# A change to a kernel

A Trainium2 kernel in Tile. Each change is traced through the code before it is run; then its result is given, and at the end why.

## The inputs

From the reference program:

~~~python
D_MODEL = 1024
BATCH = 1
SEQ = 256
DEPTH = 2
GRID_W = 64
CTX_LEN = 256
QBLOCK = 128
ROPE_THETA = 10000.0
NORM_EPS = 1e-6
N_MOD = 6
MIX_WIDTH = D_MODEL
HEAD_DIM = 64
GQA_HEADS = 8
GQA_KV_HEADS = 2
GQA_GROUP = GQA_HEADS // GQA_KV_HEADS
GQA_WIDTH = GQA_HEADS * HEAD_DIM
DIFF_HEADS = 4
DIFF_QK_DIM = HEAD_DIM // 2
DIFF_V_DIM = HEAD_DIM
DIFF_WIDTH = DIFF_HEADS * DIFF_V_DIM
MLA_HEADS = 4
MLA_Q_RANK = 192
MLA_KV_RANK = 128
MLA_NOPE_DIM = 64
MLA_ROPE_DIM = 32
MLA_V_DIM = 64
MLA_WIDTH = MLA_HEADS * MLA_V_DIM
IN_SPLITS = (GQA_HEADS * HEAD_DIM, GQA_KV_HEADS * HEAD_DIM, GQA_KV_HEADS * HEAD_DIM,
             DIFF_HEADS * 2 * DIFF_QK_DIM, DIFF_HEADS * 2 * DIFF_QK_DIM, DIFF_HEADS * DIFF_V_DIM,
             MLA_Q_RANK, MLA_KV_RANK, MLA_ROPE_DIM)
IN_WIDTH = sum(IN_SPLITS)
D_FF_DENSE = 2816
N_EXPERTS = 8
TOP_K = 2
D_FF_EXPERT = 1792
kernel_name = "hybrid_diffusion_prefix_block"
~~~

The reference program's inputs, by name, type and shape:

~~~text
x: float32 [1, 256, 1024]
c: float32 [1, 1024]
ctx: float32 [1, 256, 1024]
c_ctx: float32 [1024]
w_mod: float32 [2, 1024, 6144]
b_mod: float32 [2, 6144]
g_attn: float32 [2, 1024]
g_ffn: float32 [2, 1024]
w_in: float32 [2, 1024, 1888]
w_out: float32 [2, 1024, 1024]
gqa_gq: float32 [2, 64]
gqa_gk: float32 [2, 64]
diff_lq1: float32 [2, 32]
diff_lk1: float32 [2, 32]
diff_lq2: float32 [2, 32]
diff_lk2: float32 [2, 32]
diff_gsub: float32 [2, 64]
mla_gcq: float32 [2, 192]
mla_gckv: float32 [2, 128]
mla_wuq: float32 [2, 192, 384]
mla_wukv: float32 [2, 128, 512]
ffn_w_in: float32 [1, 1024, 5632]
ffn_w_out: float32 [1, 2816, 1024]
moe_router: float32 [1, 1024, 8]
moe_w_in: float32 [1, 8, 1024, 3584]
moe_w_out: float32 [1, 8, 1792, 1024]
g_final: float32 [1024]
~~~

## The kernel

This version passes the check below. Parts that the changes do not touch are left out, as marked.

~~~python
import math
from contextlib import ExitStack
import numpy as np
import concourse.bass as bass
import concourse.tile as tile
from concourse import mybir
F32 = mybir.dt.float32
F32R = mybir.dt.float32r
I32 = mybir.dt.int32
AF = mybir.ActivationFunctionType
ALU = mybir.AluOpType
AX = mybir.AxisListType
PSUM = bass.MemoryType.PSUM
P = 128
D = 1024
KC = D // P
NTOK = 512
SEQ = 256
GRID_W = 64
EPS = 1e-6
W_IN = 1888
FF = 2816
NE = 8
FE = 1792
C_ID = 0
C_TRI = 128
C_IOTA = 256
C_BLK = 384
C_SEL = C_BLK + 2
C_ONE = C_SEL + 6
C_DOWN = C_ONE + 2
C_R64 = C_DOWN + NE
C_R32 = C_R64 + 2 * 2 * 64
C_END = C_R32 + 2 * 2 * 32
# ... lines 35 to 49 left out
    rows = (t // GRID_W).astype(np.float32)
# ... lines 51 to 62 left out
class Net:
    def __init__(self, tc, a, out):
        self.tc, self.nc, self.a, self.out = tc, tc.nc, a, out
    def split(self, raw, hi, lo, scale=None):
        nc = self.nc
        if scale is None:
            nc.scalar.copy(out=hi, in_=raw)
            return nc.vector.tensor_tensor(out=lo, in0=raw, in1=hi.bitcast(F32), op=ALU.subtract)
        else:
            nc.scalar.activation(out=hi, in_=raw, func=AF.Copy, scale=scale)
            nc.vector.scalar_tensor_tensor(out=lo, in0=raw, scalar=scale, in1=hi.bitcast(F32),
                                           op0=ALU.mult, op1=ALU.subtract)
    def rstd(self, pool, ss, n):
        v = self.nc.vector
        m = ss.shape[1]
        y = pool.tile([P, 40], F32, tag="rsy", name="rsy")[:, 0:m]
        t = pool.tile([P, 40], F32, tag="rst", name="rst")[:, 0:m]
# ... lines 80 to 88 left out
    def mm3(self, out, ah, al, bh, bl, first, last):
        t = self.nc.tensor
        t.matmul(out, lhsT=ah, rhs=bh, start=first, stop=False)
        t.matmul(out, lhsT=ah, rhs=bl, start=False, stop=False)
        t.matmul(out, lhsT=al, rhs=bh, start=False, stop=last)
    def setup(self, sp):
        nc, a = self.nc, self.a
        cp = self.cp
        cc = sp.tile([16, P], F32, tag="cc", name="cc")
# ... lines 98 to 100 left out
        self.c = cp.tile([P, C_END], F32, tag="consts", name="consts")
        q.dma_start(self.c[:, 0:P], a["consts"][:, 0:P])
        self.ident = self.c[:, C_ID:C_ID + P]
        small = sp.tile([36, P], F32, tag="small", name="small")
# ... lines 105 to 109 left out
        bias = sp.tile([96, P], F32, tag="bias", name="bias")
        q.dma_start(bias, a["b_mod"].rearrange("l (k p) -> (l k) p", p=P))
        gcq = sp.tile([4, 96], F32, tag="gcq", name="gcq")
        q.dma_start(gcq, a["mla_gcq"].rearrange("l (k p) -> (l k) p", p=96))
        q.dma_start(self.c[:, P:C_END], a["consts"][:, P:C_END])
        self.cols = cp.tile([P, 148], F32, tag="cols", name="cols")
        self.sc = cp.tile([P, KC, 32], F32, tag="sc", name="sc")
        self.gcqc = cp.tile([96, 4], F32, tag="gcqc", name="gcqc")
        nc.gpsimd.memset(self.sc, 0.0)
        ps = self.ps.tile([P, 512], F32, tag="tr", name="ps_c")
# ... lines 120 to 122 left out
        ps = self.ps.tile([P, 512], F32, tag="tr", name="ps_small")
# ... lines 124 to 130 left out
    def setup_rows(self):
        nc, a = self.nc, self.a
        cp = self.cp
        q = nc.scalar
        self.gqk = cp.tile([P, 2, 2, 64], F32, tag="gqk", name="gqk")
        for j, n in enumerate(("gqa_gq", "gqa_gk")):
            q.dma_start(self.gqk[:, j], a[n].rearrange("l d -> (l d)")[None, :].to_broadcast([P, 128])
                        .rearrange("p (l d) -> p l d", l=2))
        self.bm = cp.tile([24, 512], F32, tag="bm", name="bm")
        q.dma_start(self.bm, a["b_mod"].rearrange("l (j n) -> (l j) n", n=512))
    def lambdas(self, sp):
        nc, cp, a = self.nc, self.cp, self.a
        lq = sp.tile([P, 4, 2, 32], F32, tag="lq", name="lq")
# ... lines 144 to 146 left out
        pr = sp.tile([P, 4, 32], F32, tag="lpr", name="lpr")
        nc.vector.tensor_tensor(out=pr[:, 0:2], in0=lq[:, 0], in1=lq[:, 1], op=ALU.mult)
        nc.vector.tensor_tensor(out=pr[:, 2:4], in0=lq[:, 2], in1=lq[:, 3], op=ALU.mult)
        ls = sp.tile([P, 4], F32, tag="lsum", name="lsum")
        nc.vector.tensor_reduce(out=ls, in_=pr, axis=AX.X, op=ALU.add)
        nc.scalar.activation(out=ls, in_=ls, func=AF.Exp)
        self.nlam = cp.tile([P, 2], F32, tag="nlam", name="nlam")
        self.gsub = cp.tile([P, 2], F32, tag="gsub", name="gsub")
# ... lines 155 to 159 left out
    def mod_gate(self, l, m):
# ... lines 161 to 163 left out
        acc = self.ps.tile([P, 512], F32, tag="mod", name=f"mod{l}{m}")
        for g in range(4):
            raw = self.rawp.tile([P, 2, D], F32, tag="raw", name=f"wm{l}{m}{g}")
# ... lines 167 to 175 left out
        self.gp[l, m] = cp.tile([P, 512], F32, tag=f"gp{m}", name=f"gp{l}{m}")
        nc.scalar.copy(out=self.gp[l, m], in_=acc)
    def product(self, acc, q, k, rhs, start, stop):
        self.nc.tensor.matmul(acc[32 * q:32 * q + 32, :], lhsT=self.sc[:, k, :], rhs=rhs, start=start, stop=stop,
                              tile_position=(0, 32 * q))
    def mod_half(self, l, m, half):
        nc, cp = self.nc, self.cp
        w = self.a["w_mod"][l].rearrange("(k p) n -> p k n", p=P)
        o = cp.tile([P, 4, 2], F32, tag=f"AB{m}{l}{half}", name=f"AB{l}{m}{half}")
        (self.B if m in (0, 3) else self.A)[l, m, half] = o
        acc = self.ps.tile([P, 512], F32, tag="mod" if self.modtag == "mod" or m else "pv", name=f"mod{l}{m}{half}")
        n0 = m * D + half * 512
        for g in range(2):
            raw = self.rawp.tile([P, 4, 512], F32, tag="raw", name=f"wm{l}{m}{half}{g}")
# ... lines 190 to 192 left out
        part = self.partp.tile([P, 512], F32, tag="part", name=f"part{l}{m}{half}")
        nc.scalar.copy(out=part, in_=acc)
        pc = self.ps.tile([P, 512], F32, tag=self.modtag, name=f"modc{l}{m}{half}")
# ... lines 196 to 198 left out
        def col(n):
            return self.cols[:, n + 4 * half:n + 4 * half + 4][:, :, None].to_broadcast([P, 4, 2])
# ... lines 201 to 204 left out
    def shift_scale(self, l, m, k, st):
        half, j = k // 4, k % 4
        return self.A[l, m + 1, half][:, j, 1 - st:2 - st], self.B[l, m, half][:, j, 1 - st:2 - st]
    def gate_rows(self, pool, l, m, st, bank=None):
        nc = self.nc
        t = pool.tile([P, D], F32, tag="gate", name=f"gate{l}{m}{st}")
        for half in range(2):
            ps = self.ps.tile([P, 512], F32, tag=bank or BANKS["gate"], name=f"gr{l}{m}{st}{half}")
            sel = self.c[:, C_SEL + 2 * half + 1 - st:C_SEL + 2 * half + 2 - st]
            nc.tensor.matmul(ps, lhsT=sel.to_broadcast([P, P]), rhs=self.gp[l, m], start=True, stop=True)
            nc.scalar.copy(out=t[:, half * 512:half * 512 + 512], in_=ps)
        return t
    def norms(self, pool, xs, name):
        nc = self.nc
        ss = pool.tile([P, len(xs)], F32, tag="nss", name=f"ss{name}")
        out = []
        for i, x in enumerate(xs):
            xn = pool.tile([P, D], F32, tag="xn", name=f"xn{name}{i}")
# ... lines 223 to 229 left out
    def norm_t(self, pre, xs, l, m, st, hh, hl, xn=None, ks=range(KC)):
# ... lines 231 to 233 left out
        for k0 in ks[::2]:
            ps = self.ps.tile([P, 512], F32, tag="tr", name=f"nt{n}{k0}")
            h = pre.tile([P, 512], F32, tag="hmod", name=f"hm{n}{k0}")
            for u in range(2):
# ... lines 238 to 241 left out
                A, B = self.shift_scale(l, m, k, st)
# ... lines 243 to 247 left out
    def h_wide(self, pool, name):
        out = []
        for t in ("hh", "hl"):
            x = pool.tile([P, KC, 256], F32R, tag=t, name=f"{t}{name}")
            out.append([x[:, k] for k in range(KC)])
        return out
    def h_tiles(self, pool, name):
        return [[pool.tile([P, 256], F32R, tag=f"{t}{k}", name=f"{t}{name}{k}") for k in range(KC)] for t in ("hh", "hl")]
    def project(self, l, h, c0, n, cs, dest):
# ... lines 257 to 260 left out
        wh, wl = [None] * KC, [None] * KC
        for k0 in range(0, KC, step):
            raw = self.rawp.tile([P, step, n], F32, tag="raw", name=f"wi{l}{c0}{cs[0]}{k0}")
            nc.sync.dma_start(raw, w[:, k0:k0 + step, c0:c0 + n])
            for j in range(0, step, half):
                th = self.wp.tile([P, half, n], F32R, tag="wh", name=f"wih{l}{c0}{cs[0]}{k0}{j}")
                tl = self.wp.tile([P, half, n], F32R, tag="wl", name=f"wil{l}{c0}{cs[0]}{k0}{j}")
# ... lines 268 to 270 left out
        for pair in (cs[i:i + 2] for i in range(0, len(cs), 2)):
            pss = [self.ps.tile([P, 512], F32, tag="mm", name=f"pj{l}{c0}{c}") for c in pair]
# ... lines 273 to 280 left out
    def rope(self, out, x, ct, st, heads, dim, t, tmp):
        v = self.nc.vector
        cb = ct[:, None, :].to_broadcast([P, heads, dim])
        sb = st[:, None, :].to_broadcast([P, heads, dim]).rearrange("p h (i two) -> p h i two", two=2)
        xs = x.rearrange("p h (i two) -> p h i two", two=2)
        ts = tmp.rearrange("p h (i two) -> p h i two", two=2)
        for j in range(2):
            v.tensor_tensor(out=ts[:, :, :, j], in0=xs[:, :, :, 1 - j], in1=sb[:, :, :, j], op=ALU.mult)
        v.tensor_tensor(out=t, in0=x, in1=cb, op=ALU.mult)
        v.tensor_tensor(out=out, in0=t, in1=tmp, op=ALU.add)
    def rope32(self, x, c, heads, name):
        t = self.pp.tile([P, 640], F32, tag="t2", name=f"r2{name}")[:, 0:32 * heads].rearrange("p (h d) -> p h d", d=32)
        tmp = self.pp.tile([P, 640], F32, tag="t1", name=f"r1{name}")[:, 0:32 * heads].rearrange("p (h d) -> p h d", d=32)
        ct = self.c[:, C_R32 + (c - 2) * 32:C_R32 + (c - 1) * 32]
        st = self.c[:, C_R32 + c * 32:C_R32 + (c + 1) * 32]
        self.rope(x, x, ct, st, heads, 32, t, tmp)
    def nat(self, kind, c, n):
        t = self.natp[c].tile([P, n], F32, tag=f"{kind}{c}", name=f"{kind}{self.l}{c}")
        self.n[kind, c] = t
        return t
    def gqa_kv(self, h, cs):
        for c in cs:
            self.nat("gkv", c, 256)
        self.project(self.l, h, 512, 256, cs, lambda c: [(0, 256, self.n["gkv", c])])
    def gqa_q(self, h, cs):
        for c in cs:
            self.nat("gq", c, 512)
        self.project(self.l, h, 0, 512, cs, lambda c: [(0, 512, self.n["gq", c])])
    def gqa_tables(self):
        nc = self.nc
        tab = self.pp.tile([P, 2, 2, 2, 64], F32, tag="tabg", name=f"tabg{self.l}", bufs=1)
# ... lines 312 to 322 left out
    def gqa_prep(self, cs, with_q, tab):
        nc, l = self.nc, self.l
        nh = 10 if with_q else 2
        ss = self.pp.tile([P, 20], F32, tag="gss", name=f"gss{l}{cs[0]}")
        for i, c in enumerate(cs):
            sq = self.pp.tile([P, 640], F32, tag="t1", name=f"gsq{l}{c}").rearrange("p (h d) -> p h d", d=64)
# ... lines 329 to 335 left out
        for i, c in enumerate(cs):
            for j, (kind, f, e) in enumerate((("gq", 0, nh - 2), ("gkv", nh - 2, nh))):
# ... lines 338 to 341 left out
                t = self.pp.tile([P, 640], F32, tag="t2", name=f"gt{l}{c}{j}")[:, 0:64 * n].rearrange("p (h d) -> p h d", d=64)
                if c >= 2:
                    tmp = self.pp.tile([P, 640], F32, tag="t1", name=f"gtm{l}{c}{j}")[:, 0:64 * n].rearrange("p (h d) -> p h d", d=64)
# ... lines 345 to 354 left out
    def diff_kv(self, h, cs):
        for c in cs:
            self.nat("dkv", c, 512)
        self.project(self.l, h, 1024, 512, cs, lambda c: [(0, 512, self.n["dkv", c])])
    def diff_q(self, h, cs):
        for c in cs:
            self.nat("dq", c, 256)
        self.project(self.l, h, 768, 256, cs, lambda c: [(0, 256, self.n["dq", c])])
    def diff_prep(self, cs):
        if cs[0] < 2:
            return
        for c in cs:
            self.rope32(self.n["dq", c].rearrange("p (h d) -> p h d", d=32), c, 8, f"dq{self.l}{c}")
            self.rope32(self.n["dkv", c][:, 0:256].rearrange("p (h d) -> p h d", d=32), c, 8, f"dk{self.l}{c}")
    def mla_weights(self, with_q):
        nc, l, a = self.nc, self.l, self.a
        uqh = uql = None
        if with_q:
            wuq = self.rawp.tile([P, 2, 384], F32, tag="raw", name=f"wuq{l}")
            nc.sync.dma_start(wuq[0:96], a["mla_wuq"][l].rearrange("(k p) n -> p k n", p=96))
            uqh = self.wp.tile([P, 2, 384], F32R, tag="wh", name=f"uqh{l}")
            uql = self.wp.tile([P, 2, 384], F32R, tag="wl", name=f"uql{l}")
            for k in range(2):
                self.split(wuq[0:96, k], uqh[0:96, k], uql[0:96, k], scale=self.gcqc[:, 2 * l + k:2 * l + k + 1])
        wukv = self.rawp.tile([P, 512], F32, tag="raw", name=f"wukv{l}")
        nc.sync.dma_start(wukv, a["mla_wukv"][l])
        ukh = self.wp.tile([P, 512], F32R, tag="wh", name=f"ukh{l}")
        ukl = self.wp.tile([P, 512], F32R, tag="wl", name=f"ukl{l}")
        self.split(wukv, ukh, ukl, scale=self.cols[:, 48 + l:49 + l])
        self.up = uqh, uql, ukh, ukl
    def mla_low(self, h, cs, with_q):
        for c in cs:
            self.n["mr", c] = self.pp.tile([P, 352], F32, tag=f"mr{c % 2 if self.l else c}", name=f"mr{self.l}{c}", bufs=1)
        f = 0 if with_q else 192
        self.project(self.l, h, 1536 + f, 352 - f, cs, lambda c: [(0, 352 - f, self.n["mr", c][:, f:352])])
    def mla_prep(self, cs, with_q):
# ... lines 391 to 393 left out
        for w, c0, n in ((0, 0, 192), (1, 192, 128)):
            if w == 0 and not with_q:
                continue
            ss = self.pp.tile([P, 2], F32, tag="mss", name=f"mss{l}{cs[0]}{w}")
            for i, c in enumerate(cs):
                x = self.n["mr", c][:, c0:c0 + n]
                t = self.pp.tile([P, 640], F32, tag="t1", name=f"msq{l}{c}{w}")
# ... lines 401 to 410 left out
        for i, c in enumerate(cs):
            sl = slice(i * P, (i + 1) * P)
            kr = self.n["mr", c][:, 320:352]
            if c >= 2:
                self.rope32(kr[:, None, :], c, 1, f"mk{l}{c}")
            ps = self.ps.tile([P, 512], F32, tag=BANKS["up", l], name=f"mkv{l}{c}")
            self.mm3(ps, ckh[:, sl], ckl[:, sl], ukh, ukl, True, True)
            pv = ps.rearrange("p (h d) -> p h d", d=128)
            kv = self.nat("mkv", c, 640)
            kn = kv[:, 0:384].rearrange("p (h d) -> p h d", d=96)
            nc.scalar.copy(out=kn[:, :, 0:64], in_=pv[:, :, 0:64])
            nc.scalar.copy(out=kv[:, 384:640].rearrange("p (h d) -> p h d", d=64), in_=pv[:, :, 64:128])
            nc.gpsimd.tensor_copy(out=kn[:, :, 64:96], in_=kr[:, None, :].to_broadcast([P, 4, 32]))
            if not with_q:
                continue
            ps = self.ps.tile([P, 512], F32, tag=BANKS["up", l], name=f"mq{l}{c}")
            for k in range(2):
                self.mm3(ps[:, 0:384], cq[k][0][0:96, sl], cq[k][1][0:96, sl], uqh[0:96, k], uql[0:96, k], k == 0, k == 1)
            q = self.nat("mq", c, 384)
            nc.scalar.copy(out=q, in_=ps[:, 0:384])
            if c >= 2:
                self.rope32(q.rearrange("p (h d) -> p h d", d=96)[:, :, 64:96], c, 4, f"mq{l}{c}")
    def operand(self, name, pool, tag, src, cs, width, scale=None):
        n = len(cs) * P
        ps = self.ps.tile([P, 512], F32, tag="tr", name=name)
        for i, c in enumerate(cs):
            self.nc.tensor.transpose(ps[0:width, i * P:(i + 1) * P], src(c), self.ident)
        h = pool.tile([P, n], F32R, tag=tag, name=name + "h")
        lo = pool.tile([P, n], F32R, tag=tag, name=name + "l")
        self.split(ps[0:width, 0:n], h[0:width], lo[0:width], scale=scale)
        return h, lo
    def score_fn(self, q, k, r0, n):
        rows = slice(r0, r0 + n)
        def sf(s, qi):
            sl = slice(qi * P, (qi + 1) * P)
            self.mm3(s, q[0][rows, sl], q[1][rows, sl], k[0][rows], k[1][rows], True, True)
        return sf
    def transposed(self, name, src, cs):
        ps = self.ps.tile([P, 512], F32, tag="tr", name=name)
        for i, c in enumerate(cs):
            self.nc.tensor.transpose(ps[:, i * P:(i + 1) * P], src(c), self.ident)
        return ps[:, 0:len(cs) * P]
    def gqa_keys(self, name, src, cs):
        nc = self.nc
        ps = self.transposed(name, src, cs)
        n = len(cs) * P
        hi = self.ap_.tile([P, 2, n], F32R, tag="kg", name=name + "h", bufs=1)
        lo = self.ap_.tile([P, n], F32R, tag="k2k", name=name + "l")
        for u in range(2):
            own = slice(64 * u, 64 * u + 64)
            nc.scalar.copy(out=hi[own, u], in_=ps[own])
            nc.vector.tensor_tensor(out=lo[own], in0=ps[own], in1=hi[own, u].bitcast(F32), op=ALU.subtract)
            nc.scalar.copy(out=hi[64 - 64 * u:128 - 64 * u, u], in_=ps[own])
        return hi, lo
    def gqa_queries(self, name, src, cs, scale):
        nc = self.nc
        ps = self.transposed(name, src, cs)
        q = self.ap_.tile([P, 2, len(cs) * P], F32R, tag="qg", name=name)
        for u in range(2):
            own = slice(64 * u, 64 * u + 64)
            nc.scalar.activation(out=q[own, u], in_=ps[own], func=AF.Copy, scale=scale)
            nc.vector.scalar_tensor_tensor(out=q[64 - 64 * u:128 - 64 * u, u], in0=ps[own], scalar=scale,
                                           in1=q[own, u].bitcast(F32), op0=ALU.mult, op1=ALU.subtract)
        return q
    def gqa_scores(self, q, k, u):
        own = slice(64 * u, 64 * u + 64)
        def sf(s, qi):
            sl = slice(qi * P, (qi + 1) * P)
            self.nc.tensor.matmul(s, lhsT=q[:, u, sl], rhs=k[0][:, u], start=True, stop=False)
            self.nc.tensor.matmul(s, lhsT=q[own, u, sl], rhs=k[1][own], start=False, stop=True)
        return sf
    def pairs(self, qcs, kcs):
        n, l = self.n, self.l
        g = {}
        def gqa(i):
            kv = i // 2
            if "k" not in g:
                g["k"] = self.gqa_keys(f"gk{l}", lambda c: n["gkv", c][:, 0:128], kcs)
            fns = []
            for u in range(2):
                j = (2 * i + u) % 4
                if j not in g:
                    g[j] = self.gqa_queries(f"gq{l}{j}", lambda c: n["gq", c][:, P * j:P * j + P], qcs, 64 ** -0.5)
                fns.append([self.gqa_scores(g[j], g["k"], kv)])
            v = [n["gkv", c][:, 128 + 64 * kv:192 + 64 * kv] for c in kcs]
            return fns, (v, v), None
        def diff(i):
            k = self.operand(f"dk{l}{i}", self.ap_, "k2k", lambda c: n["dkv", c][:, P * i:P * i + P], kcs, P)
            q = self.operand(f"dq{l}{i}", self.ap_, "q1k", lambda c: n["dq", c][:, P * i:P * i + P], qcs, P, 32 ** -0.5)
            fns = [[self.score_fn(q, k, 64 * u + 32 * j, 32) for j in range(2)] for u in range(2)]
            v = [[n["dkv", c][:, 256 + P * i + 64 * u:320 + P * i + 64 * u] for c in kcs] for u in range(2)]
            return fns, v, self.nlam[:, l:l + 1]
        def mla(i):
            fns = []
            for h in (2 * i, 2 * i + 1):
                k = self.operand(f"mk{l}{h}", self.ap_, "k2k", lambda c: n["mkv", c][:, 96 * h:96 * h + 96], kcs, 96)
                q = self.operand(f"mq{l}{h}", self.ap_, "q1k", lambda c: n["mq", c][:, 96 * h:96 * h + 96], qcs, 96, 96 ** -0.5)
                fns.append([self.score_fn(q, k, 0, 96)])
            v = [[n["mkv", c][:, 384 + P * i + 64 * u:448 + P * i + 64 * u] for c in kcs] for u in range(2)]
            return fns, v, None
        return [lambda i=i: gqa(i) for i in range(4)] + [lambda i=i: diff(i) for i in range(2)] + [lambda i=i: mla(i) for i in range(2)]
    def pair_steps(self, pairs, st, nk, oT):
        ready = {}
        def operands(i):
            ready[i] = pairs[i]()
        def attend(i):
            fns, v, comb = ready.pop(i)
            self.attend_pair(f"{self.l}{st}{i}", fns, nk, v, comb,
                             self.finish_diff if comb is not None else self.finish_plain, oT[i])
        steps = {f"O{i}": lambda i=i: operands(i) for i in range(8)}
        steps.update({f"A{i}": lambda i=i: attend(i) for i in range(8)})
        steps["E"] = self.finish_late
        return steps
    @staticmethod
    def follow(plan, steps):
        for step in plan.split():
            steps[step]()
    def attend_pair(self, name, score_fns, nk, vs, comb, finish, o):
# ... lines 529 to 532 left out
        acc = self.ps.tile([P, 512], F32, tag="pv", name=f"pv{name}")
        sums = self.ap_.tile([P, 2, 2], F32, tag="sm", name=f"sm{name}") if plain else None
        both = []
        for hi in range(2):
            pt = self.ap_.tile([P, nk, 256], F32, tag="pt", name=f"pt{name}{hi}")
            for q0 in range(0, 2, per):
                ps_ = []
                for si, sf in enumerate(score_fns[hi]):
                    nm = f"{name}{hi}{q0}{si}"
                    s = self.ps.tile([P, 512], F32, tag="s", name=f"s{nm}")
                    st = self.ap_.tile([P, 4], F32, tag="st", name=f"st{nm}")
                    p = self.ap_.tile([P, 512], F32, tag="p", name=f"p{nm}")
                    for u in range(per):
                        sf(s[:, u * nkeys:(u + 1) * nkeys], q0 + u)
                    nc.vector.tensor_reduce(out=st[:, 0:per], in_=s.rearrange("p (u k) -> p u k", u=per), axis=AX.X,
                                            op=ALU.max, negate=True)
                    for u in range(per):
                        o_ = slice(u * nkeys, (u + 1) * nkeys)
                        total = sums[:, q0 + u, hi:hi + 1] if plain else st[:, 2 + u:3 + u]
                        nc.scalar.activation(out=p[:, o_], in_=s[:, o_], func=AF.Exp, bias=st[:, u:u + 1], scale=1.0,
                                             accum_out=total)
# ... lines 554 to 560 left out
                for u in range(0 if plain else per):
                    o_ = slice(u * nkeys, (u + 1) * nkeys)
                    if hi >= ACT_FROM[self.l, nk]:
                        nc.scalar.activation(out=p[:, o_], in_=p[:, o_], func=AF.Copy, scale=st[:, 2 + u:3 + u])
                    else:
# ... lines 566 to 569 left out
                tp = self.ps.tile([P, 512], F32, tag="tr", name=f"tp{name}{hi}{q0}")
# ... lines 571 to 580 left out
        if plain:
            r = self.ap_.tile([P, 2, 2, 64], F32, tag="rb", name=f"r{name}")
# ... lines 583 to 592 left out
    def finish_late(self):
        if self.late:
            self.late()
        self.late = None
    def finish_plain(self, name, o, acc):
        f = self.ap_.tile([P, 256], F32, tag="rb", name=f"rb{name}")
        self.nc.scalar.copy(out=f, in_=acc[:, 256:512])
        self.nc.vector.tensor_tensor(out=o, in0=acc[:, 0:256], in1=f, op=ALU.mult)
    def finish_diff(self, n, out, acc):
        nc = self.nc
        o = self.ap_.tile([P, 256], F32, tag="do", name=f"do{n}")
        sq = self.ap_.tile([P, 256], F32, tag="dsq", name=f"dsq{n}")
        nc.scalar.copy(out=o, in_=acc[:, 0:256])
        nc.gpsimd.tensor_tensor(out=sq, in0=o, in1=o, op=ALU.mult)
        return lambda: self.norm_heads(n, out, o, sq)
    def norm_heads(self, n, out, o, sq):
        nc = self.nc
        ss_ps = self.ps.tile([P, 512], F32, tag="tr", name=f"dss{n}")
# ... lines 611 to 613 left out
        ss = self.ap_.tile([P, 4], F32, tag="dss", name=f"dsc{n}")
        nc.vector.tensor_copy(ss, ss_ps[:, 0:4])
        r = self.rstd(self.ap_, ss, 64)
        rb = self.ap_.tile([P, 4, 64], F32, tag="dsq", name=f"drb{n}")
        nc.vector.tensor_copy(rb, r[:, :, None].to_broadcast([P, 4, 64]))
        rps = self.ps.tile([P, 512], F32, tag="tr", name=f"drs{n}")
# ... lines 620 to 623 left out
    def out_project(self, l, st, wop, oT, resid, parts, hp=None, wp=None):
# ... lines 625 to 628 left out
        for ks in parts:
# ... lines 630 to 632 left out
            for k0 in ks[::2]:
                raw = self.rawp.tile([P, 2, D], F32, tag="raw", name=f"wo{l}{st}{k0}")
                nc.sync.dma_start(raw, w[:, k0:k0 + 2])
                for k in (k0, k0 + 1):
                    wh[k] = (wp or self.wp).tile([P, D], F32R, tag="wh", name=f"woh{l}{st}{k}")
                    wl[k] = (wp or self.wp).tile([P, D], F32R, tag="wl", name=f"wol{l}{st}{k}")
                    self.split(raw[:, k - k0], wh[k], wl[k])
            for i in range(2):
                sl = slice(i * P, (i + 1) * P)
                for half in range(2):
                    o = slice(half * 512, half * 512 + 512)
                    ps = self.ps.tile([P, 512], F32, tag=BANKS["out", l, st], name=f"op{l}{st}{ks[0]}{i}{half}")
# ... lines 645 to 647 left out
    def gated(self, pool, x, ps, gate, name, soon=False):
        t = pool.tile([P, 512], F32, tag="ot", name=f"ot{name}", bufs=2)
        self.nc.vector.tensor_tensor(out=t, in0=ps, in1=gate, op=ALU.mult)
        (self.nc.vector if soon else self.nc.gpsimd).tensor_tensor(out=x, in0=x, in1=t, op=ALU.add)
    def ffn_group(self, g, streams, fp, rawp, utags, ytags, ys=None, last=True):
# ... lines 653 to 657 left out
        for j in range(2):
            raw = rawp.tile([P, 4, 2, 256], F32, tag="raw", name=f"fi{n}{j}")
# ... lines 660 to 662 left out
        rawo = rawp.tile([P, 2, D], F32, tag="raw", name=f"fo{n}")
# ... lines 664 to 666 left out
        for f in range(2):
            wh, wl = [], []
            for j in range(2):
                th = self.wp.tile([P, 4, 2, P], F32R, tag="wh", name=f"fwh{n}{f}{j}")
                tl = self.wp.tile([P, 4, 2, P], F32R, tag="wl", name=f"fwl{n}{f}{j}")
# ... lines 672 to 674 left out
            for st, sp, (hh, hl), _, _ in streams:
                p = self.ps.tile([P, 512], F32, tag=utags[un % len(utags)], name=f"fp{n}{f}{st}")
# ... lines 677 to 681 left out
                s = sp.tile([P, 256], F32, tag="fs", name=f"fs{n}{f}{st}", bufs=2)
                nc.scalar.activation(out=s, in_=p[:, 0:256], func=AF.Silu)
                nc.vector.tensor_tensor(out=s, in0=s, in1=p[:, 256:512], op=ALU.mult)
                h = sp.tile([P, 256], F32R, tag="fhh", name=f"fhh{n}{f}{st}", bufs=4)
                lo = sp.tile([P, 256], F32R, tag="fhl", name=f"fhl{n}{f}{st}", bufs=4)
                self.split(s, h, lo)
                ht[st, f] = (h, lo)
        for f in range(2):
            wh = self.wp.tile([P, D], F32R, tag="wh", name=f"foh{n}{f}")
            wl = self.wp.tile([P, D], F32R, tag="wl", name=f"fol{n}{f}")
# ... lines 692 to 694 left out
        for st, sp, _, gate, resid in streams:
            for c in range(2):
                sl = slice(c * P, (c + 1) * P)
                for half in range(2):
# ... lines 699 to 701 left out
                    else:
                        p, first = self.ps.tile([P, 512], F32, tag=ytags[yn % len(ytags)], name=f"y{name}"), True
# ... lines 704 to 712 left out
    def router_terms(self, l):
        nc, cp = self.nc, self.cp
        room = cp.tile([P, 2 * KC + 1, NE], F32, tag="gqk", name="router")
        router, self.rs, self.lb = room[:, 0:KC], room[:, KC:2 * KC], room[:, 2 * KC]
        nc.scalar.dma_start(router, self.a["moe_router"][0].rearrange("(k p) e -> p k e", p=P))
        ps = self.ps.tile([P, 512], F32, tag=BANKS["lb"], name="lgps")
        for k in range(KC):
            A, B = self.shift_scale(l, 3, k, 1)
            nc.vector.tensor_scalar(out=self.rs[:, k], in0=router[:, k], scalar1=A, scalar2=None, op0=ALU.mult)
            nc.tensor.matmul(ps[:, 0:8], lhsT=B.to_broadcast([P, P]), rhs=router[:, k], start=(k == 0), stop=(k == KC - 1))
        nc.vector.tensor_copy(self.lb, ps[:, 0:8])
    def route(self, l, mp, rp, resid):
# ... lines 725 to 727 left out
        lg_ps = self.ps.tile([P, 512], F32, tag="mm", name="lgps2")
        ss = rp.tile([P, 2], F32, tag="nss", name="ssr")
        for i, x in enumerate(resid):
            sq = rp.tile([P, D], F32, tag="xn", name=f"xnr{i}")
# ... lines 732 to 735 left out
            for k0 in (0, 4):
                ps = self.ps.tile([P, 512], F32, tag="tr", name=f"rt{i}{k0}")
                for k in range(4):
                    nc.tensor.transpose(ps[:, k * P:(k + 1) * P], x[:, (k0 + k) * P:(k0 + k + 1) * P], self.ident)
                t = rp.tile([P, 512], F32, tag="rh", name=f"rh{i}{k0}", bufs=4)
# ... lines 741 to 745 left out
        self.xnh, self.xnl = ([mp.tile([P, D], F32R, tag=f"xn{t}{i}", name=f"xn{t}{i}") for i in range(2)] for t in "hl")
        xn = rp.tile([P, D], F32, tag="xn", name="xnm")
# ... lines 748 to 752 left out
        def t(shape, p=rp):
            n[0] += 1
            return p.tile([P] + shape, F32, tag=f"rt{n[0]}", name=f"rtile{n[0]}")
        def b8(x):
            return x[:, :, None].to_broadcast([P, 2, NE])
# ... lines 758 to 777 left out
        both = t([3, NE], mp)
        v.memset(both[:, 0], 0.0)
        v.tensor_tensor(out=both[:, 1:3], in0=sel[0], in1=sel[1], op=ALU.add)
        ps = self.ps.tile([P, 512], F32, tag="mm", name="posps")
# ... lines 782 to 788 left out
        self.pos = mp.tile([P, 2, NE], F32, tag="pos", name="pos")
# ... lines 790 to 793 left out
        def gates():
# ... lines 795 to 800 left out
            self.gates = mp.tile([P, 2, NE], F32, tag="gates", name="gates")
# ... lines 802 to 805 left out
            ps = self.ps.tile([P, 512], F32, tag="tr", name="mostps")
# ... lines 807 to 810 left out
            self.most = mp.tile([P, 1], I32, tag="most", name="most")
# ... lines 812 to 814 left out
    def expert_weights(self, pool):
        self.xw, self.turn, self.early = pool, 0, {}
    def early_weights(self):
        self.raws = [(self.rawp, "raw")]
        for k in range(BUFS["early"]["n"]):
            self.early[k] = self.weights_in(0, 0, k, "b0", True)
        self.turn = 0
    def load(self, shape, src, name):
        p, tag = self.raws[self.turn % len(self.raws)]
        self.turn += 1
        raw = p.tile(shape, F32, tag=tag, name=name)
        self.nc.sync.dma_start(raw, src)
        return raw
    def weights_in(self, e, half, k, b, parts=False):
        w = self.a["moe_w_in"][0][e].rearrange("(k p) (g f) -> p k g f", p=P, g=2)
        raw = self.load([P, 2, 896], w[:, k, :, 896 * half:896 * half + 896], f"wi{b}{e}{half}{k}")
        wh = self.xw.tile([P, 2, 896], F32R, tag="wh", name=f"wih{b}{e}{half}{k}")
        wl = self.xw.tile([P, 2, 896], F32R, tag="wl", name=f"wil{b}{e}{half}{k}")
# ... lines 833 to 840 left out
    def experts(self, l, mp, xp, block, acc, resid, first):
# ... lines 842 to 845 left out
        if block:
            pos = xp.tile([P, 2, NE], F32, tag="pos2", name="pos2")
            nc.vector.tensor_scalar(out=pos, in0=self.pos, scalar1=-float(P * block), scalar2=None, op0=ALU.add)
        disp, dts = {}, {}
        def dispatch(e0):
            for i in range(2):
                disp[i] = xp.tile([P, 2, P], F32R, tag=f"disp{i}", name=f"disp{b}{i}{e0}", bufs=2)
                last = nc.vector.tensor_tensor(out=disp[i], in0=iota, op=ALU.is_equal,
                                               in1=pos[:, i, e0:e0 + 2][:, :, None].to_broadcast([P, 2, P]))
            return last.ins
        def transposed_dispatch(e0):
            dt = xp.tile([P, 2, 256], F32R, tag="dispT", name=f"dispT{b}{e0}", bufs=2)
            ps = self.ps.tile([P, 512], F32, tag="tr", name=f"dT{b}{e0}")
# ... lines 859 to 862 left out
            ps = self.ps.tile([P, 512], F32, tag="tr", name=f"gs{b}{e0}")
# ... lines 864 to 867 left out
            gsl = xp.tile([P, 2], F32, tag="gsl", name=f"gsl{b}{e0}", bufs=2)
# ... lines 869 to 872 left out
        def gather(e0):
            dispatched = dispatch(e0)
            tiles = {(e, s): xp.tile([P, KC, P], F32R, tag=f"xe{s}", name=f"xe{b}{e}{s}", bufs=3)
                     for e in (e0, e0 + 1) for s in "hl"}
            for k0 in range(0, KC, 2):
                ps = self.ps.tile([P, 512], F32, tag="tr", name=f"ga{b}{e0}{k0}")
                tmp = xp.tile([P, 512], F32, tag="xtmp", name=f"xt{b}{e0}{k0}", bufs=1)
                for u in range(2):
# ... lines 881 to 885 left out
                    A, B = self.shift_scale(l, 3, k, 1)
# ... lines 887 to 898 left out
        def up(e, half):
            banks = [[self.ps.tile([P, 512], F32, tag=tag, name=f"gu{b}{e}{half}{tag}{j}") for j in range(2)] for tag in ("mm", "s")]
# ... lines 901 to 911 left out
            hn = xp.tile([P, 896], F32, tag="hn", name=f"hn{b}{e}{half}", bufs=1)
# ... lines 913 to 916 left out
            hh = xp.tile([P, 7, P], F32R, tag="hth", name=f"hth{b}{e}{half}", bufs=2)
            hl = xp.tile([P, 7, P], F32R, tag="htl", name=f"htl{b}{e}{half}", bufs=2)
            for f0, nf in ((0, 4), (4, 3)):
                ps = self.ps.tile([P, 512], F32, tag="tr", name=f"ht{b}{e}{half}{f0}")
# ... lines 921 to 924 left out
        def down(e, half):
            w = wo[e].rearrange("(f p) n -> p f n", p=P)
            if half == 0:
                ys[e] = [self.ps.tile([P, 512], F32, tag=t, name=f"y{b}{e}{t}") for t in ("pv", "mod")]
# ... lines 929 to 931 left out
            for f0 in range(0, 7, 2):
                nf = min(2, 7 - f0)
                raw = self.load([P, nf, D], w[:, 7 * half + f0:7 * half + f0 + nf], f"wo{b}{e}{half}{f0}")
                wh = self.xw.tile([P, nf, D], F32R, tag="wh", name=f"woh{b}{e}{half}{f0}")
                wl = self.xw.tile([P, nf, D], F32R, tag="wl", name=f"wol{b}{e}{half}{f0}")
# ... lines 937 to 949 left out
            yh = xp.tile([P, D], F32R, tag="yh", name=f"yh{b}{e}")
            yl = xp.tile([P, D], F32R, tag="yl", name=f"yl{b}{e}")
            dt, gsl = dts.pop(e)
            for o in range(2):
                sl = slice(512 * o, 512 * o + 512)
                if last:
                    yg = xp.tile([P, 512], F32, tag=("xtmp", "hn")[o], name=f"yg{b}{e}{o}", bufs=1)
# ... lines 957 to 964 left out
            for o in range(2):
                for i in range(2):
                    sl = slice(512 * o, 512 * o + 512)
                    ps = self.ps.tile([P, 512], F32, tag="mm" if last and o else "tr", name=f"sc{b}{e}{i}{o}")
# ... lines 969 to 999 left out
    def run(self):
        tc, nc = self.tc, self.nc
        CTX, LAT = 0, 1
        with ExitStack() as top:
            def pool(stack, name, bufs=1, side="left"):
                return stack.enter_context(tc.tile_pool(name=name, bufs=bufs, side=side, reuse_waits="tile"))
            self.cp = pool(top, "consts")
            self.rawp = pool(top, "raw", bufs=RAW_BUFS)
            real = top.enter_context(tc.tile_pool(name="psum", bufs=2, space=PSUM))
            class Banks:
                def tile(_, shape, dt, tag, name):
                    return real.tile(shape, dt, tag=tag, name=name, bufs=1 if tag in ("pv", "mod") else 2)
            self.ps = Banks()
            def tokens(p, st, eng):
                src = self.a["x" if st == LAT else "ctx"]
                out = []
                for c in range(2):
                    x = p.tile([P, D], F32, tag=f"x{st}{c}", name=f"x{st}{c}", bufs=1)
                    eng.dma_start(x, src[0, c * P:(c + 1) * P, :])
                    out.append(x)
                return out
# ... lines 1021 to 1023 left out
            def o_tiles(name):
                t = [mix.tile([P, 4, 256], F32, tag=f"oT{i}", name=f"oT{name}{i}") for i in range(2)]
                return [t[k // 4][:, k % 4] for k in range(KC)]
# ... lines 1027 to 1035 left out
            for st in range(2):
                h.append([[hp.tile([P, 256], F32R, tag=f"{t}{st}{k}", name=f"{t}0{st}{k}") for k in range(KC)] for t in ("hh", "hl")])
# ... lines 1038 to 1055 left out
            def more():
                if todo:
                    job = todo.pop(0)
                    (self.mod_gate if len(job) == 2 else self.mod_half)(*job)
            both = ((0, 1), (2, 3))
            everyone = (0, 1, 2, 3)
            with ExitStack() as s:
# ... lines 1063 to 1065 left out
                class Nat:
                    def __init__(_, c):
                        _.c = c
                    def tile(_, shape, dt, tag, name):
                        p = natq if _.c < 2 and tag[:2] in ("gq", "dq", "mq") else natk
                        return p.tile(shape, dt, tag=tag, name=name)
# ... lines 1072 to 1095 left out
            class NormC:
                def tile(_, shape, dt, tag, name):
                    if tag == "xn":
                        return self.wp.tile(shape, dt, tag="wh", name=name)
                    return fp.tile(shape, dt, tag={"hmod": "ot"}.get(tag, tag), name=name, bufs=2 if tag == "hmod" else None)
            class NormX:
                def tile(_, shape, dt, tag, name):
                    if tag == "xn":
                        return fx.tile(shape, dt, tag=tag, name=name, bufs=2)
                    return fp.tile(shape, dt, tag={"hmod": "ot"}.get(tag, tag), name=name, bufs=2 if tag == "hmod" else None)
            def norm_ffn(p, st, tiles):
                hs = self.h_tiles(p, f"f{st}")
                self.norm_t(tiles, resid[st], 0, 3, st, *hs)
                return st, p, hs, self.gate_rows(p, 0, 5, st), resid[st]
# ... lines 1110 to 1121 left out
                def context_group():
                    self.ffn_group(len(done), fctx, fp, self.rawp, utags, ytags)
                    done.append(1)
# ... lines 1125 to 1131 left out
            with ExitStack() as s:
# ... lines 1133 to 1136 left out
                class Both:
                    def tile(_, shape, dt, tag, name, bufs=None):
                        return (fp if tag == "ot" else fx).tile(shape, dt, tag=tag, name=name, bufs=bufs)
# ... lines 1140 to 1143 left out
                def turn(kind):
                    groups[kind] += 1
                    return groups[kind] - 1
                def context_alone():
                    g = turn("F")
                    self.ffn_group(g, fctx, fp, self.rawp, utags, ("s", "s", "pv", "mod"), ys["F"], g == alone - 1)
                def raws():
                    wox.close()
                    rawf.append(pool(s, "rawf", bufs=3, side="right"))
                def latent_alone():
                    g = turn("L")
                    self.ffn_group(g, flat, fp, rawf[0], utags, ytags, ys["L"], g == alone - 1)
                def norm_context():
                    hc.extend(self.h_wide(hp, "1c"))
                    self.norm_t(NormX(), resid[CTX], 1, 0, CTX, *hc)
# ... lines 1159 to 1178 left out
            class Rooms:
                turn = 0
                def tile(_, shape, dt, tag, name, bufs=None):
                    if tag == "q1k":
                        if not _.turn:
                            _.ring = [natk.tile([P, KC, 256], F32R, tag=t, name=f"ring{t}") for t in ("hh", "hl")]
                        _.turn += 1
                        return _.ring[_.turn // KC % 2][:, _.turn % KC]
                    return rooms.get(tag, at1).tile(shape, dt, tag=tag, name=name, bufs=bufs)
# ... lines 1188 to 1191 left out
            class NormL:
                def tile(_, shape, dt, tag, name):
                    if tag == "xn":
                        return rcp.tile(shape, dt, tag=f"x0{name[-1]}", name=name, bufs=1)
                    return pp.tile(shape, dt, tag=tag, name=name)
            pp = self.pp
            xn = self.norms(NormL(), resid[LAT], "1x")
            def norm_lat():
                h[LAT] = self.h_wide(natk, "1x")
                self.norm_t(NormL(), None, 1, 0, LAT, *h[LAT], xn=xn)
            steps = self.pair_steps(self.pairs(lat, everyone), LAT, 4, oT)
            late = ExitStack()
            def widen():
                rstack.close()
                wop = pool(late, "wo1")
                rooms["k2k"] = self.limits(pool(attn, "at1x", bufs=2), BUFS["wide"])
                def project_out():
                    attn.close()
                    self.router_terms(1)
                    self.expert_weights(pool(top, "xw", bufs=XW_BUFS, side="right"))
                    self.out_project(1, LAT, wop, oT, resid[LAT], ((0, 1, 2, 3), (4, 5), (6, 7)), hp)
                    self.early_weights()
                steps["w"] = project_out
            steps.update({
                "M": more,
                "gkc": lambda: self.gqa_kv(h, both[CTX]),
                "gkl": lambda: self.gqa_kv(h, lat),
                "gka": lambda: self.gqa_kv(h, everyone),
                "gql": lambda: self.gqa_q(h, lat),
                "dkc": lambda: self.diff_kv(h, both[CTX]),
                "dkl": lambda: self.diff_kv(h, lat),
                "dka": lambda: self.diff_kv(h, everyone),
                "dql": lambda: self.diff_q(h, lat),
                "mkc": lambda: self.mla_low(h, both[CTX], False),
                "mkl": lambda: self.mla_low(h, lat, True),
                "gc": lambda: self.gqa_prep(both[CTX], False, tab),
                "gl": lambda: self.gqa_prep(lat, True, tab),
                "mc": lambda: self.mla_prep(both[CTX], False),
                "ml": lambda: self.mla_prep(lat, True),
                "dl": lambda: self.diff_prep(lat),
                "nl": norm_lat,
                "wide": widen,
            })
            self.follow(PLAN_1, steps)
# ... lines 1236 to 1238 left out
            with ExitStack() as s:
                mp = pool(s, "moe")
                acc = [mix.tile([P, D], F32, tag=f"oT{i}", name=f"macc{i}") for i in range(2)]
# ... lines 1242 to 1244 left out
                with ExitStack() as s2:
                    self.experts(1, mp, pool(s2, "exp"), 0, acc, resid[LAT], True)
                gf = mix.tile([P, D], F32, tag="oT0", name="gf")
                nc.sync.dma_start(gf, self.a["g_final"][None, :].to_broadcast([P, D]))
                over = nc.values_load(self.most[0:1, 0:1], min_val=0, max_val=SEQ)
                with tc.If(over > P):
                    with ExitStack() as s2:
                        self.experts(1, mp, pool(s2, "exp2"), 1, acc, resid[LAT], False)
                fin = pool(s, "fin", bufs=2)
                halves = (slice(0, 512), slice(512, D))
                ss = fin.tile([P, 2, 2], F32, tag="nss", name="ssfin")
                out = [fin.tile([P, D], F32, tag="xn", name=f"xnfin{i}") for i in range(2)]
# ... lines 1257 to 1263 left out
                sums = fin.tile([P, 2], F32, tag="nst", name="sums")
# ... lines 1265 to 1274 left out
    def limits(pool, sizes, names={}):
        class Limited:
            def tile(_, shape, dt, tag, name, bufs=None):
                tag = names.get(tag, tag)
                return pool.tile(shape, dt, tag=tag, name=name, bufs=bufs or sizes.get(tag))
        return Limited()
RAW_BUFS = 4
W_BUFS = 4
XW_BUFS = 4
BANKS = {'lb': 'tr', 'gate': 'mm', ('up', 0): 'tr', ('up', 1): 's', ('out', 0, 0): 'mm', ('out', 0, 1): 's', ('out', 1, 1): 'mm'}
BUFS = {'ctx': {'k2k': 9, 'q1k': 8, 'qg': 4, 'p': 3, 'pt': 2, 'st': 10, 'do': 1, 'dsq': 1, 'rb': 2},
        'lat': {'k2k': 9, 'q1k': 6, 'qg': 5, 'p': 3, 'pt': 3, 'st': 11, 'do': 1, 'dsq': 2, 'rb': 1},
        'lat1': {'k2k': 1, 'qg': 4, 'p': 4, 'pt': 2, 'st': 7, 'do': 1, 'dsq': 2, 'rb': 2},
        'wide': {'k2k': 10},
        'early': {'n': 1}}
ACT_FROM = {(0, 2): 0, (0, 4): 0, (1, 4): 0}
COPY_ACT = {(0, 2): (0, 1, 0, 1), (0, 4): (1, 1, 1, 0), (1, 4): (1, 1, 1, 0)}
PLAN_C = ("gk lam gq mk gc O2 O0 O1 A0 O3 mc O7 A1 M ml O6 M A2 M dk A3 A6 dq O4 M A4 O5 gl A7 dl A5 M M E")
PLAN_X = ("O4 wc O0 O3 A0 O2 nc A2 O1 A4 M O6 O5 A5 M A3 F M A1 O7 F A6 A7 E F")
PLAN_F = ("w M raw F n F J J J J J J M c L L L L L")
PLAN_1 = ("dkc nl M gkc gql mkc gkl mkl gc mc gl O0 dkl A0 ml dql O1 dl wide O3 A1 M O2 O6 A2 O5 O4 O7 A3 "
          "A4 A5 M M M A6 A7 E w")
_INS = ["x", "c", "ctx", "c_ctx", "w_mod", "b_mod", "g_attn", "g_ffn", "w_in", "w_out", "gqa_gq", "gqa_gk",
        "diff_lq1", "diff_lk1", "diff_lq2", "diff_lk2", "diff_gsub", "mla_gcq", "mla_gckv", "mla_wuq", "mla_wukv",
        "ffn_w_in", "ffn_w_out", "moe_router", "moe_w_in", "moe_w_out", "g_final"]
def kernel(**inputs):
    import concourse.bacc as bacc
    from concourse.bass_utils import run_bass_kernel_spmd
    nc = bacc.Bacc("TRN2", target_bir_lowering=False, num_devices=1, dynamic_dma_scratch_size=1024)
    arrays, aps = {}, {}
    given = {n: np.ascontiguousarray(inputs[n]) for n in _INS}
    given["consts"] = shape_constants()
    for name, x in given.items():
        arrays[f"in_{name}_dram"] = x
        aps[name] = nc.dram_tensor(f"in_{name}_dram", x.shape, mybir.dt.from_np(x.dtype), kind="ExternalInput").ap()
    out = nc.dram_tensor("out_0_dram", (1, SEQ, D), F32, kind="ExternalOutput").ap()
# ... lines 1311 to 1315 left out
~~~

## The check

Each version is built for the chip and then run in the instruction-level simulator with its race detector on. The run must end, and the outputs must be finite and agree with the reference within bounds. A version can fail by a data race, a semaphore race, a deadlock, NaN or inf, wrong values, a read of memory that it has not written, or a refusal by the build. The simulator fills memory that was never written with NaN and refuses most reads of bytes that still belong to an earlier tile. Tile gives a tile its slot at its first write; tiles of one tag take their slots in the order in which the code first writes them, while other ready work may be reordered; a deadlock over slots is found when the kernel is built. The race detector takes semaphore waits and drains, with what follows from them, as order. Queue order serves between TensorE's matmuls and transposes, except in the row-tile case below; on another engine it does not order a compute instruction's write after an earlier compute instruction's read, whatever the distance. It also counts as data races, when nothing orders them, two engines on one PSUM bank and 32-partition quadrant, reads included; two matmuls from different row tiles of one tiling mode into one bank and quadrant; and two Pool instructions in which different Q7 cores both read or both write the same 16 partitions, the cores being counted from each operand's start partition. A wait on an engine's compute instruction covers its earlier compute instructions. Most reads of SBUF or PSUM bytes last written under another tensor's name are refused, padding included.

## Change 1, to the kernel above

~~~diff
--- before.py
+++ after.py
@@ -454,13 +454,14 @@
         nc = self.nc
         ps = self.transposed(name, src, cs)
         n = len(cs) * P
-        hi = self.ap_.tile([P, 2, n], F32R, tag="kg", name=name + "h", bufs=1)
-        lo = self.ap_.tile([P, n], F32R, tag="k2k", name=name + "l")
+        both = self.ap_.tile([P, 4, n], F32R, tag="kg", name=name, bufs=1)
+        hi, lo = both[:, 0:2], both[:, 2:4]
         for u in range(2):
-            own = slice(64 * u, 64 * u + 64)
+            own, other = slice(64 * u, 64 * u + 64), slice(64 - 64 * u, 128 - 64 * u)
             nc.scalar.copy(out=hi[own, u], in_=ps[own])
-            nc.vector.tensor_tensor(out=lo[own], in0=ps[own], in1=hi[own, u].bitcast(F32), op=ALU.subtract)
-            nc.scalar.copy(out=hi[64 - 64 * u:128 - 64 * u, u], in_=ps[own])
+            nc.scalar.copy(out=hi[other, u], in_=ps[own])
+            for rows in (own, other):
+                nc.vector.tensor_tensor(out=lo[rows, u], in0=ps[own], in1=hi[own, u].bitcast(F32), op=ALU.subtract)
         return hi, lo
     def gqa_queries(self, name, src, cs, scale):
         nc = self.nc
@@ -473,11 +474,10 @@
                                            in1=q[own, u].bitcast(F32), op0=ALU.mult, op1=ALU.subtract)
         return q
     def gqa_scores(self, q, k, u):
-        own = slice(64 * u, 64 * u + 64)
         def sf(s, qi):
             sl = slice(qi * P, (qi + 1) * P)
             self.nc.tensor.matmul(s, lhsT=q[:, u, sl], rhs=k[0][:, u], start=True, stop=False)
-            self.nc.tensor.matmul(s, lhsT=q[own, u, sl], rhs=k[1][own], start=False, stop=True)
+            self.nc.tensor.matmul(s, lhsT=q[:, u, sl], rhs=k[1][:, u], start=False, stop=True)
         return sf
     def pairs(self, qcs, kcs):
         n, l = self.n, self.l
@@ -1282,10 +1282,10 @@
 W_BUFS = 4
 XW_BUFS = 4
 BANKS = {'lb': 'tr', 'gate': 'mm', ('up', 0): 'tr', ('up', 1): 's', ('out', 0, 0): 'mm', ('out', 0, 1): 's', ('out', 1, 1): 'mm'}
-BUFS = {'ctx': {'k2k': 9, 'q1k': 8, 'qg': 4, 'p': 3, 'pt': 2, 'st': 10, 'do': 1, 'dsq': 1, 'rb': 2},
-        'lat': {'k2k': 9, 'q1k': 6, 'qg': 5, 'p': 3, 'pt': 3, 'st': 11, 'do': 1, 'dsq': 2, 'rb': 1},
-        'lat1': {'k2k': 1, 'qg': 4, 'p': 4, 'pt': 2, 'st': 7, 'do': 1, 'dsq': 2, 'rb': 2},
-        'wide': {'k2k': 10},
+BUFS = {'ctx': {'k2k': 8, 'q1k': 8, 'qg': 4, 'p': 3, 'pt': 2, 'st': 10, 'do': 1, 'dsq': 1, 'rb': 2},
+        'lat': {'k2k': 8, 'q1k': 6, 'qg': 5, 'p': 3, 'pt': 3, 'st': 11, 'do': 1, 'dsq': 2, 'rb': 1},
+        'lat1': {'qg': 4, 'p': 4, 'pt': 2, 'st': 7, 'do': 1, 'dsq': 1, 'rb': 1},
+        'wide': {'k2k': 9},
         'early': {'n': 1}}
 ACT_FROM = {(0, 2): 0, (0, 4): 0, (1, 4): 0}
 COPY_ACT = {(0, 2): (0, 1, 0, 1), (0, 4): (1, 1, 1, 0), (1, 4): (1, 1, 1, 0)}
~~~

### Trace

1. The diff, hunk by hunk.
   - `gqa_keys`: `hi` (tag `kg`, [P,2,n]) and `lo` (tag `k2k`, [P,n]) become views of one `kg` tile [P,4,n]. The low part is now written for both row halves.
   - `gqa_scores`: the second matmul contracts all 128 rows against `k[1][:, u]`.
   - `BUFS`: `k2k` goes 9 to 8 in `ctx` and `lat`. In `lat1` the `k2k` entry goes, `dsq` is 2 to 1 and `rb` is 2 to 1. In `wide`, `k2k` goes 10 to 9.

2. Who writes the new tile? For u=0, own=0:64 and other=64:128. ScalarE writes `hi[0:64,0]` and `hi[64:128,0]` from `ps[0:64]`; VectorE writes `lo[0:64,0]` and `lo[64:128,0]`. For u=1, own=64:128, and the same four writes fill index 1. All 128 partitions of all four n-wide blocks are written under the new tile's name before a score matmul reads `k[0][:, u]` or `k[1][:, u]`. No unwritten byte is read.

3. Are the new operands legal? `lo[rows, u]` takes `in0=ps[own]` from PSUM and `in1=hi[own, u].bitcast(F32)` from SBUF. That is one PSUM tensor and one SBUF tensor, so the quadrant hazard that the Trainium skill's VectorE page gives for two SBUF inputs does not arise. The output starts 64 partitions away from the inputs, as `gqa_queries` does with `q[64 - 64 * u:128 - 64 * u, u]`. Chained slices of a tile are ordinary access patterns. The operands are legal.

4. Are the values right? `q[:, u]` holds the query's high part in rows own and its low part in rows other. The first matmul gives qh·kh + ql·kh. The old second gave qh·kl. The new one, with `lo` in both halves, gives qh·kl + ql·kl, which is the complete product. Both matmuls now use the same 128 rows, so both write `s` from one full row span. This place gains a small term and nothing else.

5. Is there a PSUM conflict in `gqa_keys`? ScalarE and VectorE both read `ps[own]` in one bank. They are accesses to one tile, which Tile orders by bank; the VectorE reads also depend on ScalarE's `hi[own, u]`. The extra `lo[other]` write comes before the matmul that reads it, as a tracked dependency. Closed.

6. Space. In `ctx`, n=256: `kg` grows 2048 B and `k2k` loses 1024 B. In `lat`, n=512: `kg` grows 4096 B and `k2k` loses 2048 B. In `lat1`, `kg` grows 4096 B against 2048 + 1024 + 1024 removed, net 0, and `wide` loses 2048 B. The pool totals depend on omitted lines, so the full sum cannot be formed.

7. `k2k` in PLAN_C with 8 slots. O2, O0, O1 and O3 now take none. O7 takes 4 (two heads, h and lo) and O6 takes 4: 8 live. A6 frees 4 before O4 (2) and O5 (2) ask; O7's 4 stay held until A7. 4+2+2 = 8. It fits.

8. `k2k` in PLAN_X with 8 slots. O4 takes 2; A4 precedes O6 (4) and O5 (2). Even with O4 unreleased the sum is 8. A5 stands before O7, so O6's 4 and O7's 4 make 8. It fits.

9. `dsq` and `rb` at 1 in `lat1`. `ctx` runs `norm_heads` with `dsq` 1 and `do` 1. In `lat1`, `do` was already 1, so A5's `o` already had to follow A4's `norm_heads`, and A5's `sq` follows that `o`. `lat` has `rb` 1 with the same `finish_plain`. What consumes `r` in `attend_pair` is omitted; nothing printed makes `r` outlive the copy into `f`.

10. `wide` with 9 slots. Was the removed slot the one that `lo` used? In PLAN_1, O0 precedes `wide`, and `rooms["k2k"] = self.limits(...)` is set only in `widen`. The old `lo` therefore lived in `at1` (the `lat1` entry of 1), not in the ring of 10. So the ring lost a slot that `lo` never used.

11. Count the demand after `wide`: `O3 A1 M O2 O6 A2 O5 O4 O7 A3 A4 A5 M M M A6`. O6 writes 4, O5 2, O4 2: 8 live, released by A6, A5 and A4 respectively, all after O7 in the code. A1, A2 and A3 are GQA and hold no `k2k`. O7 writes 4 more: k-h and k-lo for head 2, then k-h and k-lo for head 3.

12. Old count, 10. Head 2's pair takes slots 9 and 10, so its `ps` (tag `tr`, 2 slots) is released. Its q operand passes through `tr`. Head 3's k `ps` takes a `tr` slot and waits for `k2k`; head 3's q `ps` uses the other `tr` slot and releases it, since `q1k` comes from the `Rooms` ring (O6, O5 and O4 use 8 of KC=8 entries, O7 goes on into the next ring). A3's and A4's `tp` tiles then cycle through that one `tr` slot, A4 frees 2 `k2k`, and head 3 completes. So 10 suffices.

13. New count, 9. Head 2's `h` takes slot 9. Its `lo` finds no slot. The split `out=lo, in0=raw` still has to read `ps`, so head 2's k `ps` keeps `tr` slot one. Head 2's q `ps` goes through `tr` slot two and is released. Head 3's k transposes then take `tr` slot two; its `h` is later in `k2k` order than head 2's `lo`, so it waits too. Both `tr` slots are held.

14. Can anything free one? Head 3's q `ps` is next on `tr` and cannot be written. A3's `tp` (`tag="tr"`) is later in the order of that tag, and so is A4's. The `k2k` slots come back only from A4, A5 or A6, each needing a `tp`. The circle closes: head 2's `lo` waits for A4's release, A4's `tp` waits for `tr`, `tr` waits for head 2's `lo`. Reordering other work does not help, because first writes within a tag keep code order. The omitted lines of `attend_pair` cannot remove the printed `tp` allocation.

15. Weighing. Values, operands, initialisation and bank order hold up. A space refusal is possible but cannot be summed. The slot circle in PLAN_1 follows from printed lines on every schedule, and is found when the kernel is built. The forecast is a deadlock over `k2k` and `tr`.

Verdict before the run: it deadlocks (chance of passing: 7 in 100).

### Result

The version deadlocked.

~~~text
DeadlockException: Deadlock detected!
Tile wib0005_10201 (needed by I-10202, InstDMACopy from kernel.py::826) is waiting for a slot of tag 'hh' of pool 'h1' (bufs=1); all of that tag's slots are held by hho11_9662.
Tile wib0006_10219 (needed by I-10220, InstDMACopy from kernel.py::826) is waiting for a slot of tag 'hl' of pool 'h1' (bufs=1); all of that tag's slots are held by hlo11_9663.
Tile mk12l_9011 (needed by I-9013, InstTensorTensor from kernel.py::70) is waiting for a slot of tag 'k2k' of pool 'at1x' (bufs=9); all of that tag's slots are held by dk10h_8996, dk10l_8997, dk11h_8982, dk11l_8983, mk10h_8880, mk10l_8881, mk11h_8896, mk11l_8897, mk12h_9010.
Tile mq13_9028 (needed by I-9029, InstMatmult from kernel.py::437) is waiting for a slot of tag 'tr' of pool 'psum' (bufs=2); all of that tag's slots are held by mk12_9005, mk13_9019.
Tile p114000_9109 (needed by I-9114, InstActivation from kernel.py::552) is waiting for a slot of tag 'p' of pool 'at1' (bufs=4); all of that tag's slots are held by p113000_9038, p113010_9051, p113100_9065, p113110_9078.
Tile s114010_9134 (needed by I-9137, InstMatmult from kernel.py::91) is waiting for a slot of tag 's' of pool 'psum' (bufs=2); all of that tag's slots are held by s114000_9107, s114001_9116.
Tile op11010_9724 (needed by I-9725, InstMatmult from kernel.py::91) is waiting for a slot of tag 'mm' of pool 'psum' (bufs=2); all of that tag's slots are held by op11000_9692, op11001_9708.
Tile woh114_9762 (needed by I-9764, InstTensorCopy from kernel.py::69) is waiting for a slot of tag 'wh' of pool 'w' (bufs=4); all of that tag's slots are held by woh110_9674, woh111_9678, woh112_9684, woh113_9688.
Tile wib0002_10081 (needed by I-10082, InstDMACopy from kernel.py::826) is waiting for a slot of tag 'raw' of pool 'raw' (bufs=4); all of that tag's slots are held by wib0000_9864, wib0001_10069, wo114_9760, wo116_9814.
[cut]
~~~

## Trying a fix

Steps 13 and 14 found it: `mk12l` waits for `k2k` of `at1x` (bufs=9; eight slots from O4 to O6, one `mk12h`), while `mk12` and `mk13` hold both `tr` slots and `mq13` waits. Step 10's ring entry, cut from 10 to 9, is the fault.

~~~diff
--- before.py
+++ after.py
@@ -1286,5 +1286,5 @@
         'lat': {'k2k': 8, 'q1k': 6, 'qg': 5, 'p': 3, 'pt': 3, 'st': 11, 'do': 1, 'dsq': 2, 'rb': 1},
         'lat1': {'qg': 4, 'p': 4, 'pt': 2, 'st': 7, 'do': 1, 'dsq': 1, 'rb': 1},
-        'wide': {'k2k': 9},
+        'wide': {'k2k': 10},
         'early': {'n': 1}}
 ACT_FROM = {(0, 2): 0, (0, 4): 0, (1, 4): 0}
~~~

With ten slots `mk12l` is written, `mk12` leaves `tr`, and A3 and A4 can proceed beside `mk13`, as in the passing kernel. The restored slot costs 2048 B, but `lat1` is net 0, so the two entries together need what they needed before. The risks are a left-out `rooms` entry that puts `kg` in another pool, and a later circle over the single `dsq` or `rb` slot; `ctx` and `lat` already run with such counts. Chance of passing: 86 in 100.

The patched version passed the check.

The run confirms that a ring of ten `k2k` slots builds and that the rest of the change passes with it. It did not test a count above ten or the other size cuts one by one, and the patched version was not run on a chip. The patch cures the fault. It gives up the one slot that the change saved in `wide`. Another place to mend is `PLAN_1`, with A4 ahead of O7; that is untried.

## Why change 1 failed

First writes within a tag keep code order, as the check states, and a slot returns only after its tile's readers. So while a tile cannot get its `k2k` slot, the PSUM tile that it was to be filled from also keeps its slot. Before the change the ring had just enough slots for O7's first head, which left one `tr` slot free for A3 and A4. The old `lo` of `gqa_keys` drew on `at1` and put no demand on that ring.

On a chip. The build stops while the instructions are being ordered, so no program exists and nothing reaches a chip.

The trace in hindsight. Steps 10, 11, 13 and 14 decided it, and they hold.

Step 12 is wrong in one detail: `_.turn += 1` comes before the index, so O6, O5 and O4 take seven entries of the first ring tile and entry 0 of the second, and O7 takes entries 1 to 4 of the second. The twelve entries are still distinct, so its conclusion stands.

The patched version keeps the rest of the change and passes, which settles the doubts on space (6), the eight-slot counts (7, 8) and the single `dsq` and `rb` (9). Steps 6 and 9 rested in part on left-out lines.

To carry over. When a tile leaves a tag and the ring sizes are cut to match, check at each plan step which pool the tag's room pointed to when that tile was written, then recount the ring's peak with the PSUM slots that blocked readers hold.
